# A change to a kernel

A Trainium2 kernel in raw Bass. Each change is traced through the code before it is run; then its result is given, and at the end why.

## The inputs

From the reference program:

~~~python
D_MODEL = 2048
BATCH = 1
SEQ = 256
DEPTH = 1
SGU_WIDTH = D_MODEL // 2
SGU_CHUNK = 128
SGU_GROUPS = 8
SGU_GROUP_DIM = SGU_WIDTH // SGU_GROUPS
HY_WIDTH = D_MODEL // 2
HY_ORDER = 2
HY_SHORT = 3
HY_EMB = 33
HY_BANDS = (HY_EMB - 1) // 2
HY_FILTER_HIDDEN = 64
HY_DIRS = 2
HY_DECAY_TARGET = 1e-2
HY_FAST_DECAY = 0.3
HY_SLOW_DECAY = 1.5
HY_FILTER_INIT_SCALE = 0.05
N_BRANCHES = 2
D_FF = 4 * D_MODEL
IN_WIDTH = 2 * SGU_WIDTH + (HY_ORDER + 1) * HY_WIDTH + N_BRANCHES * D_MODEL
N_MOD = 6
DEEPNORM_ALPHA = (2.0 * DEPTH) ** 0.25
DEEPNORM_BETA = (8.0 * DEPTH) ** -0.25
LN_EPS = 1e-5
DEPTH_2 = 2
PLE_DIM = 256
POOL_EXPAND = 2
E_POOL = POOL_EXPAND * D_MODEL
POOL_WINDOWS = (2, 4, 8, 16)
N_POOL_GROUPS = len(POOL_WINDOWS)
G_POOL = E_POOL // N_POOL_GROUPS
N_HEADS = D_MODEL // 128
Q_RANK = 512
KV_RANK = 512
NOPE_DIM = 128
ROPE_DIM = 64
V_DIM = 128
QK_DIM = NOPE_DIM + ROPE_DIM
E_MLA = N_HEADS * V_DIM
ROPE_THETA = 10000.0
Q_BLOCK = 128
NEG_INF = -1e30
def setup_inputs(seed=0):
    out = dict(first_inputs(seed))
    for name, value in second_inputs(seed + 1).items():
        if name != "x":
            out[name + "_2"] = value
    return out
def setup_inputs(seed=0):
    import zlib
    import numpy as np
    out = dict(_drawn_inputs(seed))
    spreads = {}
    factors = {'b_ada': 4.589,
     'b_in': 8.0,
     'sgu_ln_g': 8.0,
     'sgu_ln_b': 8.0,
     'sgu_b': 8.0,
     'hy_conv_b': 8.0,
     'hy_w1': 5.372,
     'hy_b1': 8.0,
     'hy_w2': 4.528,
     'hy_b2': 8.0,
     'hy_freq': 8.0,
     'hy_w3': 4.513,
     'b_o': 4.278,
     'b_m1': 8.0,
     'b_m2': 3.976,
     'post_norm_2': 2.74,
     'pool_scale_2': 3.306,
     'mla_q_norm_2': 5.577,
     'mla_kv_norm_2': 3.804,
     'ple_norm_2': 23.172}
    for name, (base, spread) in spreads.items():
        noise = np.random.default_rng([zlib.crc32(name.encode()), seed]).standard_normal(out[name].shape)
        drawn = base * np.exp(spread * noise) if base else spread * noise
        out[name] = __import__('jax').numpy.asarray(drawn.astype(out[name].dtype))
    for name, factor in factors.items():
        out[name] = (out[name] * factor).astype(out[name].dtype)
    return out
~~~

## The kernel

This version passes the check below. Parts that the changes do not touch are left out, as marked.

~~~python
from contextlib import ExitStack
import math
import numpy as np
import concourse.bass as bass
from concourse import mybir
from concourse.alu_op_type import AluOpType as ALU
F32 = mybir.dt.float32
F32R = mybir.dt.float32r
I32 = mybir.dt.int32
ACT = mybir.ActivationFunctionType
AX = mybir.AxisListType
ds = bass.ds
P = 128
S = 256
D = 2048
KT = D // P
W1 = D // 2
FF = 4 * D
CH = 512
# ... lines 20 to 26 left out
NOPE, ROPE, VD = 128, 64, 128
# ... lines 28 to 30 left out
HID = 64
# ... lines 32 to 39 left out
def tables():
# ... lines 41 to 44 left out
    tokens = np.concatenate([np.arange(0, S, 2), np.arange(1, S, 2)])
# ... lines 46 to 84 left out
        self.columns = False
# ... lines 86 to 123 left out
def rounds(eng, stage, body, last=False):
    n = stage.rounds
    end = n - 1 if last else n
# ... lines 127 to 132 left out
def block_kernel(nc, a, out):
    ctx = ExitStack()
    ST = stages()
# ... lines 136 to 138 left out
    def at(name, kb, shape, dt=F32):
        return nc.alloc_sbuf_tensor_at(name, [P, *shape], dt, offset=16512 + int(kb * KB))
# ... lines 141 to 143 left out
    res = at("res", 64, [2, D])
# ... lines 145 to 154 left out
    w3 = at("w3", 148, [4 * W1])
    w3_sum = at("w3_sum", 120, [2 * W1])
    feats = at("feats", 164, [S])
    w1 = at("w1", 165, [HID])
    w2 = at("w2", 165.25, [HID])
    hid_arg = at("hid_arg", 166, [S])
# ... lines 161 to 243 left out
    ident = at("ident", 202, [P])
# ... lines 245 to 269 left out
    lat_ss = at("lat_ss", 206.875, [3, 4])
    sm_max = at("sm_max", 206.75, [4, 2])
# ... lines 272 to 277 stand in the diff
    fm_ps = [ps[:, 4 + 2 * g:6 + 2 * g, :].rearrange("p a (b s) -> p (a b) s", s=S) for g in range(2)]
    xT_ps = [ps[:, 2 * g:2 + 2 * g, :].rearrange("p a (b s) -> p (a b) s", s=S) for g in range(2)]
# ... lines 280 to 285 left out
    half_used = sem("half_used")
# ... lines 287 to 297 left out
    hidden_in = sem("hidden_in")
    w3_in = sem("w3_in")
    matrices_in = sem("matrices_in")
    tables_in = sem("tables_in")
    sgu_turned = sem("sgu_turned")
    x_loaded = sem("x_loaded")
# ... lines 304 to 313 left out
    filt_mm = sem("filt_mm")
    filt_win = sem("filt_win")
    w3_ready = sem("w3_ready")
# ... lines 317 to 326 left out
    spec_stored = [sem(f"spec_stored{i}") for i in range(4)]
# ... lines 328 to 415 left out
    ADA_COLS = [0, 1, 3, 2, 4, 5]
# ... lines 417 to 420 left out
    def chunk_end(st, i, c):
        pattern = "".join(f + r for f, r in st.chunks[:c + 1])
        return st.half(i, pattern.rindex("w")) + 2
    def end(st):
        return chunk_end(st, st.rounds - 1, len(st.chunks) - 1)
# ... lines 426 to 429 left out
    def wait_spectra(eng):
        for slot in range(4):
            eng.wait_ge(spec_stored[slot], 16)
# ... lines 433 to 438 left out
    def first_half(q, c, half):
        return ST["first"].half(0, group_weights(q, c)) + half + 1
    def spec_bank(it, m):
        return 4 + 2 * m if it < 2 else 6
# ... lines 443 to 454 left out
    def cols(c):
        return slice(c * CH, (c + 1) * CH)
    def wait_chunk(eng, st, c, t):
        if c < 3:
            eng.wait_ge(half_used, chunk_end(st, c if st.rounds > 1 else 0, c if st.rounds == 1 else 0))
        elif t == 0:
            eng.wait_ge(first_done, 1 + [ST[name] for name in WIDE].index(st))
        else:
            eng.wait_ge(half_used, end(st))
    @block.sync
    def _(sync):
# ... lines 466 to 486 left out
        def by_chunk(w, q, col, kts=4, width=CH):
            return w.rearrange("(k p) n -> p k n", p=P)[:, kts * q:kts * (q + 1), ds(col, width)]
        w_ada = a["w_ada"][0].rearrange("(k p) n -> p k n", p=P)
        def ada(n, block_n):
            col = ADA_COLS[block_n] * D
# ... lines 492 to 617 left out
        for n in range(6):
            heads, part = (slice(8 * n, 8 * n + 8), slice(NOPE, QK)) if n < 2 else \
                (slice(4 * n - 8, 4 * n - 4), slice(0, NOPE))
            load(ST["w_uq"], 0, n, tuple(w_uq[:, k, heads, part] for k in range(4)))
        for n in range(8):
            heads, part = slice(n // 2 * 4, n // 2 * 4 + 4), slice(n % 2 * NOPE, n % 2 * NOPE + VD)
# ... lines 624 to 630 left out
        for c in range(3):
            sync.wait_ge(res_ready, RES_GATE[1] + c + 1)
            sync.dma_start(rows_out[:, :, cols(c)], res[:, :, cols(c)]).then_inc(out_stored, 16)
        for t in range(2):
            sync.wait_ge(res_ready, RES_GATE[1] + 4 + t)
            sync.dma_start(rows_out[:, t, cols(3)], res[:, t, cols(3)]).then_inc(out_stored, 16)
        sync.wait_ge(out_stored, 80)
    @block.gpsimd
    def _(pool):
        steps = [0]
        def then(ins):
            steps[0] += 1
            ins.then_inc(g_step, 1)
            pool.wait_ge(g_step, steps[0])
# ... lines 645 to 649 left out
        def start_acc(b):
# ... lines 651 to 653 left out
            col = ADA_COLS[b] * D
            pool.dma_start(buf[0:1, :], a["b_ada"][:, col:col + D]).then_inc(acc_ready[ADA_ACC[b]], 16)
        matrices = [
            (window[:], a["k_window"].rearrange("(t p) n -> p t n", p=P)),
            (dft[:, 0:2], a["k_dft"][0:2].rearrange("m (t p) n -> p m t n", p=P)),
# ... lines 659 to 673 stand in the diff
            b, o = n // 2, n % 2
            pool.dma_start(spec[:].rearrange("p a n -> p (a n)"), spec_dram[o, b]).then_inc(spec_in, 16)
# ... lines 676 to 703 left out
        pool.wait_ge(half_used, end(ST["mix"]))
        pool.wait_ge(mix_ready, 4)
        pool.dma_start(res[:], a["x"][0].rearrange("(t p) n -> p t n", p=P)).then_inc(x_again, 16)
        pool.wait_ge(normed_ready, 2)
        start_acc(5)
        def load_ln(c):
            for n, name in enumerate(("ln1_g", "ln1_b", "b_m2")):
                pool.dma_start(lnp[c % 2][:, n], a[name][0, cols(c)].partition_broadcast(P)).then_inc(ln_in[c % 2], 16)
# ... lines 712 to 718 left out
        pool.wait_ge(half_used, end(ST["m2"]))
# ... lines 720 to 726 left out
        pool.wait_ge(half_used, end(ST["pool_g"]))
        pool.dma_start(post_g[0][:], a["post_norm_2"][0].partition_broadcast(P)).then_inc(post_in[0], 16)
        pool.wait_ge(half_used, end(ST["gate0"]))
# ... lines 730 to 736 left out
    def _(pe):
        mm = nc.tensor.matmul
        def products(st, i, j, half, kt, hi, lo, banks, first, last, tiles=(0, 1)):
            slot = st.half_slot(j, half)
            pe.wait_ge(lo_split, st.half(i, j) + half + 1)
            for c in range(2):
# ... lines 743 to 745 left out
                for t in tiles:
                    bank = banks(c, t)
# ... lines 748 to 752 left out
            if 1 in tiles:
                ins.then_inc(half_used, 1)
# ... lines 755 to 826 left out
        def chunk_fm(st, i, c, m):
# ... lines 828 to 830 left out
            for kind in "".join(st.chunks[c]):
                if kind == "w":
                    for half in range(2):
                        slot = st.half_slot(j, half)
                        pe.wait_ge(lo_split, st.half(i, j) + half + 1)
                        for e in range(2):
                            k = kt + e
                            for ct in range(4):
                                wh, wl = (w[slot][:, e * CH + ct * P:e * CH + (ct + 1) * P] for w in (w_hi, w_lo))
                                to = ps[:, 2 * (m % 2) + ct // 2, ct % 2 * S:(ct % 2 + 1) * S]
                                mm(to, wl, x_hi[:, k, :], start=k == 0 and ct % 2 == 0, stop=False,
                                   skip_group_check=True)
                                mm(to, wh, x_hi[:, k, :], start=False, stop=False, skip_group_check=True)
                                ins = mm(to, wh, x_lo[:, k, :], start=False, stop=k == KT - 1,
                                         skip_group_check=True)
                        ins.then_inc(half_used, 1)
                        kt += 2
                j += 1
        def turn(g, src, q, slot=None):
# ... lines 850 to 852 left out
            for k in range(4):
                for t in range(2):
                    ins = nc.tensor.transpose(fm_ps[slot][:, k, t * P:(t + 1) * P],
                                              src[:, t, (4 * q + k) * P:(4 * q + k + 1) * P], ident[:])
            ins.then_inc(fm_full, 1)
        def turn_heads(g, q):
            pe.wait_ge(fm_empty, g - 1)
            for k in range(4):
                for t in range(2):
                    ins = nc.tensor.transpose(fm_ps[g % 2][:, k, t * P:(t + 1) * P],
                                              o_tm[:, 4 * q + k, t, :], ident[:])
            ins.then_inc(fm_full, 1)
        def ada_sum(b, bank):
            pe.wait_ge(ada_added, 16 * (b + 1))
            for k in range(KT):
                ins = mm(ps[:, bank, k:k + 1], acc[ADA_ACC[b]][:, k * P:(k + 1) * P], ones[:, 0:1],
                         start=True, stop=True)
            ins.then_inc(ada_summed, 1)
        pe.wait_ge(ident_in, 16)
# ... lines 872 to 877 stand in the diff
        def turn_vectors():
            pe.wait_ge(vectors_in, 16 * N_VECTORS)
            nc.tensor.transpose(ps[:, 3, 0:P], rows_a[:], ident[:])
            nc.tensor.transpose(ps[:, 3, P:2 * P], rows_b[:], ident[:])
            nc.tensor.transpose(ps[:, 3, 3 * P:3 * P + 120], rows_c[0:120, :], ident[0:120, 0:120])
            nc.tensor.transpose(ps[:, 3, 264:328], rows_d[0:64, :], ident[0:64, 0:64])
            pe.wait_ge(pos_ready, 1)
# ... lines 885 to 891 stand in the diff
            for k in range(4):
                for t in range(2):
                    ins = nc.tensor.transpose(xT_ps[q % 2][:, k, t * P:(t + 1) * P],
                                              res[:, t, (4 * q + k) * P:(4 * q + k + 1) * P], ident[:])
            ins.then_inc(fm_full, 1)
        def filter_product(it, d):
            o, c = it // 2, it % 2
            if it == 1:
                pe.wait_ge(spec_copied, 1 + d)
            elif it > 1:
# ... lines 902 to 909 stand in the diff
            for f in range(2):
                for t in range(2):
                    ins = mm(ps[:, spec_bank(it, m) + f, :], dft[:, m, t, f * P:(f + 1) * P],
                             (h_sum, h_dif)[m][:, t, :], start=t == 0, stop=t == 1)
            ins.then_inc(spec_mm, 1)
        def group_sum(q):
# ... lines 916 to 922 left out
            for n in range(8):
                ins = mm(ps[:, sum_bank(q), n:n + 1], group_acc[q % 2][:, n * P:(n + 1) * P], ones[:, 0:1],
# ... lines 925 to 927 left out
        def group_half(q, c, half, first=None, last=None):
            pe.wait_ge(fm_lo if half else h_lo, q + 1)
            products(st, 0, group_weights(q, c), half, 4 * q + 2 * half, x_hi, x_lo, pair(c),
                     q == 0 and half == 0 if first is None else first, q == 3 and half == 1 if last is None else last)
        def group_unit(q, c, first=None, last=None):
            group_half(q, c, 0, first, False if last is not None else None)
# ... lines 934 to 947 stand in the diff
        turn_x(1)
        spectrum(1, 0)
        turn_x(2)
# ... lines 951 to 959 stand in the diff
        group_half(0, 1, 1)
        group_half(0, 2, 0)
        spectrum(2, 1)
        group_half(0, 2, 1)
# ... lines 964 to 966 left out
        group_unit(1, 0)
        spectrum(3, 0)
        group_half(1, 1, 0)
        filter_product(3, 1)
        group_half(1, 1, 1)
        group_half(1, 2, 0)
        spectrum(3, 1)
        group_half(1, 2, 1)
        group_sum(2)
        for c in range(3):
            group_unit(2, c)
        group_unit(0, 3, True, True)
        group_sum(3)
        pe.wait_ge(mod_group, 4)
        group_unit(1, 3, True, False)
        for c in range(3):
            group_unit(3, c)
        st = ST["in_vu"]
        for n, j in enumerate(j for j, kind in enumerate(st.pattern) if kind == "w"):
            for half in range(2):
                products(st, 0, j, half, 4 * (2 + n) + 2 * half, x_hi, x_lo, pair(3), False, n + half == 2)
        st = ST["in_h"]
# ... lines 989 to 995 stand in the diff
                                                  ident[:])
                    ins.then_inc(sgu_turned, 1)
        pe.wait_ge(sgu_wT_out, 1)
        pe.wait_ge(vn_ready, 2)
        for t in range(2):
            for g in range(8):
                ins = mm(ps[:, 4 + 2 * t + g // 4, (g % 4) * P:(g % 4 + 1) * P], sgu_wT[:, g],
# ... lines 1003 to 1010 left out
        def turn_signal(n):
# ... lines 1012 to 1019 left out
            for t in range(2):
                for ct in range(4):
                    ins = nc.tensor.transpose(ps[:, 6 + t, ct * P:(ct + 1) * P], hy[b][:, 0, ct, t:S:2], ident[:])
            ins.then_inc(tm_full, 1)
        def forward(n):
# ... lines 1025 to 1030 left out
            for m in range(2):
                for t in range(2):
                    bank = ps[:, 4 + 2 * m + t, :]
                    mm(bank, dft_hi[:, m, t, 0:P], hy_lo[:, t, :], start=True, stop=False)
                    mm(bank, dft_hi[:, m, t, 0:P], hy_hi[:, t, :], start=False, stop=False)
                    ins = mm(bank, dft_lo[:, m, t, 0:P], hy_hi[:, t, :], start=False, stop=True)
            ins.then_inc(hy_f, 1)
        def inverse(n):
            pe.wait_ge(hy_split, 2 * n + 2)
            for ct in range(4):
                part = slice(ct * P, (ct + 1) * P)
                bank = ps[:, 4 + ct // 2, ct % 2 * S:(ct % 2 + 1) * S]
# ... lines 1043 to 1164 left out
        for layer in range(2):
# ... lines 1166 to 1198 left out
        for half in range(2):
            pe.wait_ge(lo_split, st.half(0, 0) + half + 1)
            slot = st.half_slot(0, half)
            for q in range(8):
                wh, wl = (w[slot][:, q * ROPE:(q + 1) * ROPE] for w in (w_hi, w_lo))
                k = 8 * half + q
                bank = ps[0:ROPE, 0, 0:S]
# ... lines 1206 to 1208 left out
            ins.then_inc(half_used, 1)
        def head_columns(st, n, m, hi, lo):
            for half in range(2):
# ... lines 1212 to 1221 left out
                ins.then_inc(half_used, 1)
# ... lines 1223 to 1250 left out
        def head_score(h):
# ... lines 1252 to 1256 left out
            for t in range(2):
                keys = slice(0, (t + 1) * P)
                bank = ps[:, 5, t * P:(2 * t + 1) * P]
# ... lines 1260 to 1269 left out
        def head_value(h):
# ... lines 1271 to 1280 left out
            mm(ps[:, 7, P:2 * P], pt[:, 2], v[:, 1], start=False, stop=True).then_inc(o_mm, 1)
# ... lines 1282 to 1332 left out
    def _(act):
        steps = [0]
        def then(ins):
            steps[0] += 1
            ins.then_inc(s_step, 1)
            act.wait_ge(s_step, steps[0])
# ... lines 1339 to 1341 left out
        def round_half(st, i, j, half):
# ... lines 1343 to 1345 left out
            if not isinstance(h, int) or h >= SLOTS:
                act.wait_ge(half_used, h - (SLOTS - 1))
            n = st.size // 2
            nc.scalar.copy(by_ktile(st, w_hi[st.half_slot(j, half)][:, 0:n]), raw_half(st, j, half)).then_inc(hi_split, 1)
        def run_at(st, i, hooks):
            n = 0
            for j, kind in enumerate(st.pattern):
                for half in range(2 if kind == "w" else 0):
                    if n in hooks:
                        hooks[n]()
                    round_half(st, i, j, half)
                    n += 1
            if n in hooks:
                hooks[n]()
        def run(st, i, hook, before=None, tail=None):
# ... lines 1361 to 1376 left out
        def direct(g, hi, scale=None, slot=None):
            act.wait_ge(fm_full, g + 1)
            bank = fm_ps[g % 2 if slot is None else slot]
            if scale is None:
                ins = nc.scalar.copy(hi, bank)
            else:
                for k in range(4):
                    ins = nc.scalar.activation(hi[:, k], bank[:, k], ACT.Copy, scale=scale[:, k:k + 1])
            ins.then_inc(direct_hi, 1)
        def direct_affine(g, q, scale, bias):
# ... lines 1387 to 1389 left out
            for k in range(2):
                n = 4 * q + k
                ins = nc.scalar.activation(y_fm[q % 2][:, k], fm_ps[g % 2][:, k], ACT.Identity, scale=scale[:, n:n + 1],
# ... lines 1393 to 1397 left out
        def affine(scale, bias, q):
            def read(k, o, i):
                n = 4 * q + k
                if bias is None:
                    return nc.scalar.activation(o, i, ACT.Copy, scale=scale[:, n:n + 1])
                return nc.scalar.activation(o, i, ACT.Identity, scale=scale[:, n:n + 1], bias=bias[:, n:n + 1])
            return read
        def rows(name):
# ... lines 1406 to 1414 stand in the diff
            (rows_a[96:128, :], rows("ple_norm_2")), (pos_i[0:2, :], rows("positions_2")),
            (rows_b[0:32, :], rows("pool_scale_2")), (rows_b[32:36, :], rows("mla_q_norm_2")),
# ... lines 1417 to 1419 left out
            (rows_c[0:24, :], rows("b_in")[2 * W1 // P:5 * W1 // P]),
# ... lines 1421 to 1424 left out
        ]
        assert len(vectors) == N_VECTORS
# ... lines 1427 to 1433 stand in the diff
        nc.scalar.activation(sig_c[:], ps[:, 4, 0:KT], ACT.Sigmoid).then_inc(c_sig, 1)
        act.wait_ge(rows_zeroed, 1)
        for dst, src in vectors[0:4]:
# ... lines 1437 to 1442 stand in the diff
        def x_turned(q):
            act.wait_ge(fm_full, q + 1)
            nc.scalar.copy(xT[:, 4 * q:4 * q + 4, :], xT_ps[q % 2]).then_inc(fm_empty, 1)
        def spectrum_out(it, m):
            act.wait_ge(spec_mm, 2 * it + m + 1)
            bank = spec_bank(it, m)
            nc.scalar.copy(spec_out[it][:, 2 * m:2 * m + 2], ps[:, bank:bank + 2, :]).then_inc(spec_copied, 1)
        def spectrum_store(it):
            act.wait_ge(spec_copied, 2 * it + 2)
            act.dma_start(spec_dram[it // 2, it % 2], spec_out[it][:].rearrange("p a n -> p (a n)")) \
                .then_inc(spec_stored[it], 16)
        def group_hi(q, half):
# ... lines 1455 to 1457 left out
            for k in (2 * half, 2 * half + 1):
                n = 4 * q + k
                ins = nc.scalar.activation(y_fm[q % 2][:, k], xT[:, n], ACT.Identity, scale=mod[:, 1, n:n + 1],
# ... lines 1461 to 1463 left out
            part = slice(2 * half, 2 * half + 2)
            nc.scalar.copy(x_hi[:, 4 * q + 2 * half:4 * q + 2 * half + 2], y_fm[q % 2][:, part]) \
                .then_inc(fm_hi if half else h_hi, 1)
        st = ST["first"]
# ... lines 1468 to 1475 stand in the diff
        x_turned(2)
# ... lines 1477 to 1484 stand in the diff
        spectrum_out(2, 1)
        group_hi(1, 0)
        group_hi(1, 1)
        group_round(1, 1)
        group_round(1, 2)
        spectrum_out(3, 0)
        group_round(2, 0)
# ... lines 1492 to 1494 left out
        for q, c in ((2, 1), (2, 2), (0, 3)):
            group_round(q, c)
        act.wait_ge(half_used, first_half(0, 3, 1))
        nc.scalar.copy(part_u[:], ps[:, 6:8, :]).then_inc(part_kept, 1)
        group_round(1, 3)
        group_hi(3, 0)
        group_hi(3, 1)
        for c in range(3):
            group_round(3, c)
        def gelu(n):
            act.wait_ge(pair_empty, n + 1)
            part = vu[:, n // 2, :, (n % 2) * CH:(n % 2 + 1) * CH]
            nc.scalar.activation(part, part, ACT.Gelu).then_inc(gelu_done, 1)
# ... lines 1508 to 1511 left out
        def round_dft(m):
            act.wait_ge(fm_lo, 4)
            if m:
# ... lines 1515 to 1522 stand in the diff
        def conv_center(n):
            act.wait_ge(half_used, chunk_end(ST["in_h"], n // 2, n % 2) if n < 4 else chunk_end(ST["in_h2"], 0, n - 4))
            act.wait_ge(pair_empty, 4 + n)
            if n >= 2:
                act.wait_ge(conv_done, n - 1)
            if n == 0:
                act.wait_ge(fm_full, 4)
                wait_spectra(act)
            z = z_fm[n % 2]
            for ct in range(4):
                ins = nc.scalar.activation(z[:, ct], ps[:, 2 * (n % 2) + ct // 2, ct % 2 * S:(ct % 2 + 1) * S],
                                           ACT.Identity, bias=conv_column("z", n, ct))
            ins.then_inc(pair_empty, 1)
            act.wait_ge(pair_empty, 5 + n)
            for ct in range(4):
                ins = nc.scalar.activation(hy[n // 3][:, n % 3, ct], z[:, ct], ACT.Identity,
                                           scale=conv_column("w", n, ct, 1), bias=conv_column("b", n, ct))
            ins.then_inc(z_fm_ready, 1)
        def sgu_std(i, c):
# ... lines 1542 to 1551 stand in the diff
                nc.scalar.activation(rstd[:, 0], rstd[:, 0], ACT.Sqrt).then_inc(std_ready, 1)
        st = ST["in_h"]
# ... lines 1554 to 1686 left out
        def pool_sigmoid(i, c):
            n = i * 2 + c
            act.wait_ge(half_used, chunk_end(ST["pool_g"], i, 2 * c + 1))
# ... lines 1690 to 1693 left out
            for t in range(2):
                ins = nc.scalar.activation(pool_gate[:, t], ps[:, 2 + t, :], ACT.Sigmoid,
                                           scale=rms[:, RMS_X2, 2, t:t + 1])
# ... lines 1697 to 1727 left out
        def proj_copy(layer, n):
# ... lines 1729 to 1731 left out
            act.wait_ge(half_used, st.half(0, n // 2) + n % 2 + 1)
            nc.scalar.copy(proj[layer][:, :, cols(n)], ps[:, 2 * (m % 2):2 * (m % 2) + 2, :]).then_inc(pair_empty, 1)
# ... lines 1734 to 1738 left out
        def gate_sigmoid(layer, c, tiles=(0, 1)):
# ... lines 1740 to 1744 left out
            else:
                act.wait_ge(half_used, chunk_end(st, c, 0))
            if c >= 2:
                act.wait_ge(res_ready, RES_GATE[layer] + c - 1)
            for t in tiles:
                ins = nc.scalar.activation(gate_sig_tm[c % 2][:, t], pair_bank(m, t), ACT.Sigmoid,
                                           scale=rms[:, RMS_H[layer], 2, t:t + 1])
# ... lines 1752 to 1782 left out
        def rope_sines():
            act.wait_ge(angles, 1)
            for table in (rope_cos, rope_sin):
                nc.scalar.activation(table[:], table[:], ACT.Sin).then_inc(sines, 1)
# ... lines 1787 to 1815 left out
        def tokens_out(st, n, m, to, c):
            act.wait_ge(half_used, chunk_end(st, 0, n))
            nc.scalar.copy(to[:, :, cols(c)], ps[:, 2 * (m % 2):2 * (m % 2) + 2, :]).then_inc(pair_empty, 1)
        def heads_out(st, n, m, to, c):
            act.wait_ge(half_used, chunk_end(st, 0, n))
# ... lines 1821 to 1869 left out
        def mla_sigmoid(c):
            st, m = ST["mla_g"], 103 + c
            act.wait_ge(half_used, chunk_end(st, 0, c))
            if c:
                act.wait_ge(o_gated, c)
            for t in range(2):
                ins = nc.scalar.activation(mla_sig[c][:, t], pair_bank(m, t), ACT.Sigmoid,
                                           scale=rms[:, RMS_H2, 2, t:t + 1])
# ... lines 1878 to 1898 left out
    def _(dve):
        steps = [0]
        tt, tsc, stt = nc.vector.tensor_tensor, nc.vector.tensor_scalar, nc.vector.scalar_tensor_tensor
        def then(ins):
            steps[0] += 1
            ins.then_inc(v_step, 1)
            dve.wait_ge(v_step, steps[0])
# ... lines 1906 to 1914 left out
        def run_at(st, i, hooks, ada=None):
            n = n_a = 0
            for j, kind in enumerate(st.pattern):
                if kind == "a":
                    block_n, kk = ada(i, n_a)
                    add_ada(st, i, j, block_n, kk)
                    n_a += 1
                for half in range(2 if kind == "w" else 0):
                    if n in hooks:
                        hooks[n]()
                    rest_half(st, i, j, half)
                    n += 1
            if n in hooks:
                hooks[n]()
        def add_ada(st, i, j, block_n, kk):
# ... lines 1930 to 1936 left out
            stt(out=buf[:], in0=raw[st.slot(j)][:], scalar=cond[:, ds(kk, 1)], in1=buf[:], op0=ALU.mult,
                op1=ALU.add).then_inc(ada_added, 1)
# ... lines 1939 to 1957 left out
        def direct_rest(g, d, hi, lo, scale=None):
            dve.wait_ge(direct_hi, d + 1)
            bank = fm_ps[g % 2]
            if scale is None:
                ins = tt(lo, bank, hi.bitcast(F32), ALU.subtract)
            else:
                for k in range(4):
                    ins = stt(out=lo[:, k], in0=bank[:, k], scalar=scale[:, k:k + 1], in1=hi[:, k].bitcast(F32),
# ... lines 1966 to 1973 left out
        def vectors_turned():
            dve.wait_ge(setup_tr, 1)
            nc.vector.tensor_copy(pos[:], ps[:, 3, 2 * P:2 * P + 2])
            nc.vector.tensor_copy(fm_a[:], ps[:, 3, 0:P])
            nc.vector.tensor_copy(fm_c[:], ps[:, 3, 3 * P:3 * P + 120])
            nc.vector.tensor_copy(fm_d[:], ps[:, 3, 264:296])
            nc.vector.tensor_copy(fm_e[:, 0], ps[:, 3, 296:296 + KT])
            tsc(fm_e[:, 1], ps[:, 3, 296 + KT:328], 1.0, None, ALU.add)
            nc.vector.tensor_copy(fm_b[:], ps[:, 3, P:2 * P]).then_inc(vectors_out, 1)
            dve.wait_ge(vectors_out, 1)
        def sine_arg(buf, n, k):
            then(tsc(n, buf, INV_2PI, MAGIC, ALU.mult, ALU.add))
            then(tsc(n, n, MAGIC, None, ALU.subtract))
            for c in TWO_PI:
                then(stt(out=buf, in0=n, scalar=-c, in1=buf, op0=ALU.mult, op1=ALU.add))
# ... lines 1989 to 1994 stand in the diff
            sine_arg(hid_arg[0:HID, :], hid_n[0:HID, :], layer).then_inc(hid_red, 1)
        def filter_part(it, d):
            dve.wait_ge(filt_mm, 2 * it + d + 1)
# ... lines 1998 to 2008 stand in the diff
            for t in range(2):
                then(tsc(rope_sin[:, t], freq[:], pos[:, t:t + 1], None, ALU.mult))
            then(sine_arg(rope_sin[:], ang_n[:], 0))
            then(tsc(rope_cos[:], rope_sin[:], math.pi / 2, None, ALU.add))
            sine_arg(rope_cos[:], ang_n[:], 0).then_inc(angles, 1)
        def add_first(q, u):
            st, j = ST["first"], group_ada(q, u)
            dve.wait_ge(raw_full[st.slot(j)], st.landed(0, j))
            if u:
                dve.wait_ge(ada_added, 8 * q + u)
            elif q >= 2:
                dve.wait_ge(group_summed, q - 1)
            buf = group_acc[q % 2]
            for e in range(2):
                part = raw[st.slot(j)][:, e * 2 * CH:(e + 1) * 2 * CH]
                gain = cond[:, 2 * u + e:2 * u + e + 1]
                if u + e == 0:
                    ins = tsc(buf[:], part, gain, None, ALU.mult)
                else:
                    ins = stt(out=buf[:], in0=part, scalar=gain, in1=buf[:], op0=ALU.mult, op1=ALU.add)
                if e == 0:
                    then(ins)
            ins.then_inc(ada_added, 1)
        def group_scale(q):
            dve.wait_ge(group_summed, q + 1)
            part = slice(4 * q, 4 * q + 4)
            tt(mod[:, 0:2, part], ps[:, sum_bank(q), 0:8].rearrange("p (b k) -> p b k", b=2), fm_e[:, :, part], ALU.add) \
                .then_inc(mod_group, 1)
        def group_lo(q, half):
            dve.wait_ge(fm_hi if half else h_hi, q + 1)
            part = slice(4 * q + 2 * half, 4 * q + 2 * half + 2)
# ... lines 2040 to 2043 left out
        def group_start(q):
            add_first(q, 0)
            group_scale(q - 1)
# ... lines 2047 to 2070 stand in the diff
        filter_part(2, 0)
        add_first(1, 3)
        group_rest(0, 2)
        add_first(1, 4)
        add_first(1, 5)
        filter_part(2, 1)
        group_rest(1, 0)
        add_first(1, 6)
        add_first(1, 7)
        group_start(2)
        filter_part(3, 0)
        group_rest(1, 1)
        add_first(2, 2)
        add_first(2, 3)
        group_rest(1, 2)
        add_first(2, 4)
        add_first(2, 5)
        filter_part(3, 1)
        group_rest(2, 0)
        add_first(2, 6)
        add_first(2, 7)
        group_start(3)
        group_rest(2, 1)
        add_first(3, 2)
        add_first(3, 3)
        group_rest(2, 2)
        add_first(3, 4)
        group_rest(0, 3)
        add_first(3, 5)
        add_first(3, 6)
        add_first(3, 7)
# ... lines 2102 to 2107 left out
        def out_of_pair(done, m, out_):
            dve.wait_ge(half_used, done)
# ... lines 2110 to 2113 left out
            bank = 2 * m if m < 4 else 2 * (m % 2)
# ... lines 2115 to 2118 left out
            tt(out_, ps[:, bank:bank + 2, :], bias, ALU.add).then_inc(pair_empty, 1)
        def vu_out(m):
            done = first_half(3, m, 1) if m < 3 else end(ST["in_vu"])
            if m == 2:
                dve.wait_ge(spec_stored[1], 16)
            out_of_pair(done, m, vu[:, m // 2, :, (m % 2) * CH:(m % 2 + 1) * CH])
        def conv_sides(n):
            dve.wait_ge(z_fm_ready, n + 1)
            z, to = z_fm[n % 2], hy[n // 3]
            col = n % 3 * (W1 // P) + n // 3 * 4
            for tap in (0, 2):
                for ct in range(4):
                    o, i = to[:, n % 3, ct], z[:, ct]
                    o, i = (o[:, 1:S], i[:, 0:S - 1]) if tap == 0 else (o[:, 0:S - 1], i[:, 1:S])
                    w = CONV["w"] + 24 * tap + col + ct
                    ins = stt(out=o, in0=i, scalar=fm_c[:, w:w + 1], in1=o, op0=ALU.mult, op1=ALU.add)
                if tap == 0:
                    then(ins)
            ins.then_inc(conv_done, 1)
        def gate_out_(n):
            if n >= 2:
                dve.wait_ge(gate_stored[n % 2], 16 * (n // 2))
            out_of_pair(chunk_end(ST["in_g"], n // 2, n % 2), 10 + n, gate_out[n % 2][:])
        def split_dft(m):
            dve.wait_ge(spec_mm, 8)
            dve.wait_ge(dft_round, m // 2 + 1)
            part = slice(0, S if m else P)
            tt(dft_lo[:, m:m + 2, :, part], dft[:, m:m + 2, :, part], dft_hi[:, m:m + 2, :, part].bitcast(F32),
               ALU.subtract).then_inc(dft_split, 1)
        run_at(ST["in_vu"], 0, {0: lambda: vu_out(0), 2: lambda: vu_out(1), 4: lambda: (split_dft(0), vu_out(2))},
# ... lines 2149 to 2154 left out
        def sgu_norm():
            dve.wait_ge(gelu_done, 2)
            for t in range(2):
                moments(vu[:, 0], W1, t)
            tsc(rstd[:, 0], mv[:, :, 1], LN_EPS, None, ALU.add).then_inc(var_ready, 1)
        def sgu_scaled(t):
            if t == 0:
                dve.wait_ge(std_ready, 1)
                then(nc.vector.reciprocal(rstd[:, 1], rstd[:, 0]))
                dve.wait_ge(sgu_consts, 32)
            v = vu[:, 0, t]
# ... lines 2166 to 2173 stand in the diff
            for t in range(2):
                dve.wait_ge(sgu_mm, t + 1)
                for g in range(8):
                    u = vu[:, 1, t, g * P:(g + 1) * P]
                    ins = stt(out=u, in0=ps[:, 4 + 2 * t + g // 4, (g % 4) * P:(g % 4 + 1) * P],
                              scalar=fm_b[:, COL["sgu_b"] + g:COL["sgu_b"] + g + 1], in1=u, op0=ALU.add, op1=ALU.mult)
            ins.then_inc(sgu_out, 1)
        def in_h2(i, c):
            conv_sides(3 + c)
# ... lines 2183 to 2185 left out
        def even_and_odd(n):
# ... lines 2187 to 2189 left out
            tt(hy_re[:, 0], ps[:, 4, :], odd[:, 0], ALU.add)
            then(tt(hy_re[:, 1], ps[:, 4, :], odd[:, 0], ALU.subtract))
            tt(ps[:, 4, :], ps[:, 6, :], odd[:, 1], ALU.add)
# ... lines 2193 to 2200 left out
        def multiply_im(n):
# ... lines 2202 to 2206 left out
            tt(k_im, k_im, hy_tmp[:], ALU.add).then_inc(hy_prod, 1)
# ... lines 2208 to 2219 left out
        def regate(n):
# ... lines 2221 to 2226 left out
            for ct in range(4):
                y, col = hy[b][:, 0, ct], COL["skip"] + 8 * o + 4 * b + ct
# ... lines 2229 to 2260 left out
        def mix_out(i, branch):
            n = i % 2
            dve.wait_ge(half_used, chunk_end(ST["mix"], 0, 2 * i + branch))
# ... lines 2264 to 2269 left out
            else:
                tt(mix_b[:], banks, gate_in[n][:, 1], ALU.mult).then_inc(pair_empty, 1)
                dve.wait_ge(pair_empty, 18 + 2 * i + 2)
                tt(mixed[n][:], mixed[n][:], mix_b[:], ALU.add).then_inc(mix_ready, 1)
# ... lines 2274 to 2348 left out
        def copy_pair(st, i, c, slot, to, free=None):
            dve.wait_ge(half_used, chunk_end(st, i, c))
# ... lines 2351 to 2369 left out
        def first_norm():
# ... lines 2371 to 2376 left out
            tsc(mod[:, 3], ps[:, 0, 0:KT], 1.0, None, ALU.add).then_inc(mod_ready, 1)
# ... lines 2378 to 2380 left out
            tt(mod[:, 5], mod[:, 5], mod[:, 2], ALU.add).then_inc(mod_ready, 1)
# ... lines 2382 to 2412 left out
        def ff_prepare(c):
# ... lines 2414 to 2421 left out
            tt(part, part, wide(shift), ALU.add).then_inc(prep_done, 1)
# ... lines 2423 to 2465 left out
        def pool_u_out(n):
            dve.wait_ge(half_used, chunk_end(ST["pool_u"], n // 2, n % 2))
# ... lines 2468 to 2488 left out
        def x2_out(n):
# ... lines 2490 to 2494 left out
            tt(part, part, wide(ln2_b[:, cols(n)]), ALU.add).then_inc(res_ready, 1)
# ... lines 2496 to 2591 left out
        def gate_add(layer, c, tiles=(0, 1)):
# ... lines 2593 to 2596 left out
            tt(res[:, part, cols(c)], res[:, part, cols(c)], gated, ALU.add).then_inc(res_ready, 1)
# ... lines 2598 to 2640 left out
        def latent_in(which):
            dve.wait_ge(half_used, chunk_end(ST["mla_in"], 0, which))
# ... lines 2643 to 2684 left out
        def w_uq_hook(i, c):
            if c == 0:
                dve.wait_ge(half_used, end(ST["k_pe"]))
# ... lines 2688 to 2790 left out
~~~

## The check

Each version is built for the chip and then run in the instruction-level simulator with its race detector on. The run must end, and the outputs must be finite and agree with the reference within bounds. A version can fail by a data race, a semaphore race, a deadlock, NaN or inf, wrong values, a read of memory that it has not written, or a refusal by the build. The simulator fills memory that was never written with NaN and refuses most reads of bytes that still belong to an earlier tile.

## Change 1, to the kernel above

~~~diff
--- before.py
+++ after.py
@@ -272,6 +272,8 @@
     sm_sum = at("sm_sum", 206.78125, [4, 2])
     sm_inv = at("sm_inv", 206.8125, [4, 2])
     hid_cols = at("hid_cols", 206.9375, [3])
+    hid_rows = at("hid_rows", 168, [HID])
+    hid_neg = at("hid_neg", 169, [S])
     COL = dict(pool_scale=0, q_norm=32, kv_norm=36, sgu_b=40, c=48, ln1_g=64, ln1_b=80, skip=100)
     CONV = dict(z=0, w=24, b=96)
     ps = ctx.enter_context(nc.psum_tensor("ps", [P, 8, CH], F32))
@@ -659,15 +661,18 @@
         ]
         for dst, src in matrices:
             pool.dma_start(dst, src).then_inc(matrices_in, 16)
-        pool.wait_ge(w3_in, 16)
-        pool.dma_start(res[:], a["x"][0].rearrange("(t p) n -> p t n", p=P)).then_inc(x_loaded, 16)
+        pool.wait_ge(w3_in, 64)
+        x_rows = a["x"][0].rearrange("(t p) n -> p t n", p=P)
+        for c in range(4):
+            pool.dma_start(res[:, :, cols(c)], x_rows[:, :, cols(c)]).then_inc(x_loaded, 16)
         pool.wait_ge(filt_mm, 8)
         start_acc(2)
         pool.wait_ge(group_summed, 4)
         start_acc(3)
-        pool.wait_ge(half_used, first_half(3, 1, 1))
+        pool.wait_ge(half_used, end(ST["in_vu"]))
         pool.dma_start(sgu_raw[:], a["sgu_w"][0].rearrange("g q p -> q g p")).then_inc(tables_in, 16)
         pool.dma_start(dft[:, 2:4], a["k_dft"][2:4].rearrange("m (t p) n -> p m t n", p=P)).then_inc(tables_in, 16)
+        pool.wait_ge(half_used, chunk_end(ST["in_h"], 0, 0))
         pool.dma_start(sgu_g[:], a["sgu_ln_g"][0].partition_broadcast(P)).then_inc(sgu_consts, 16)
         pool.dma_start(sgu_b[:], a["sgu_ln_b"][0].partition_broadcast(P)).then_inc(sgu_consts, 16)
         def load_spec(n):
@@ -872,6 +877,7 @@
         pe.wait_ge(c_in, 16)
         nc.tensor.transpose(ps[:, 4, 0:KT], c_rows[0:KT, :], ident[0:KT, 0:KT]).then_inc(c_turned, 1)
         pe.wait_ge(hidden_in, 96)
+        nc.tensor.transpose(ps[0:HID, 1, 0:3], hid_rows[0:3, :], ident[0:3, 0:3])
         mm(ps[0:HID, 0, 0:S], w1[0:EMB, :], feats[0:EMB, :], start=True, stop=True).then_inc(hid_mm, 1)
         pe.wait_ge(hid_sin, 1)
         mm(ps[0:HID, 0, 0:S], w2[0:HID, :], hid_arg[0:HID, :], start=True, stop=True).then_inc(hid_mm, 1)
@@ -885,7 +891,7 @@
             nc.tensor.transpose(ps[:, 3, 2 * P:2 * P + 2], pos_f[0:2, :], ident[0:2, 0:2]).then_inc(setup_tr, 1)
         def turn_x(q):
             if q == 0:
-                pe.wait_ge(x_loaded, 16)
+                pe.wait_ge(x_loaded, 64)
                 pe.wait_ge(vectors_out, 1)
             if q >= 2:
                 pe.wait_ge(fm_empty, q - 1)
@@ -902,8 +908,14 @@
                 pe.wait_ge(spec_copied, 2 * it + d)
             for t in range(2):
                 col = o * W1 + c * CH
-                part = w3[0:HID, 2 * W1 + col:2 * W1 + col + CH] if d else w3_sum[0:HID, col:col + CH]
-                ins = mm(ps[:, spec_bank(it, d) + t, :], hid_arg[0:HID, t * P:(t + 1) * P], part, start=True, stop=True)
+                bank, tokens = ps[:, spec_bank(it, d) + t, :], slice(t * P, (t + 1) * P)
+                bwd = w3[0:HID, 2 * W1 + col:2 * W1 + col + CH]
+                if it == 0:
+                    mm(bank, hid_arg[0:HID, tokens], w3[0:HID, 0:CH], start=True, stop=False)
+                    ins = mm(bank, (hid_neg if d else hid_arg)[0:HID, tokens], bwd, start=False, stop=True)
+                else:
+                    part = bwd if d else w3_sum[0:HID, col:col + CH]
+                    ins = mm(bank, hid_arg[0:HID, tokens], part, start=True, stop=True)
             ins.then_inc(filt_mm, 1)
         def spectrum(it, m):
             pe.wait_ge(filt_win, 2 * it + m + 1)
@@ -934,14 +946,15 @@
             group_half(q, c, 1, False if first is not None else None, last)
         pe.wait_ge(hid_sin, 2)
         pe.wait_ge(cond_ready, 1)
-        pe.wait_ge(w3_ready, 2)
+        pe.wait_ge(w3_in, 64)
         pe.wait_ge(ones_set, 2)
-        pe.wait_ge(matrices_in, 32)
         filter_product(0, 0)
         filter_product(0, 1)
+        pe.wait_ge(matrices_in, 32)
         spectrum(0, 0)
         turn_vectors()
         spectrum(0, 1)
+        pe.wait_ge(w3_ready, 2)
         filter_product(1, 0)
         filter_product(1, 1)
         turn_x(0)
@@ -951,9 +964,8 @@
         turn_x(3)
         group_sum(0)
         spectrum(1, 1)
-        group_half(0, 0, 0)
+        group_unit(0, 0)
         filter_product(2, 0)
-        group_half(0, 0, 1)
         spectrum(2, 0)
         group_half(0, 1, 0)
         filter_product(2, 1)
@@ -989,7 +1001,7 @@
         for i in range(2):
             for c in range(2):
                 chunk_fm(st, i, c, 4 + 2 * i + c)
-                if i + c == 0:
+                if 2 * i + c == 1:
                     pe.wait_ge(tables_in, 32)
                     for g in range(8):
                         ins = nc.tensor.transpose(ps[:, 4 + g // 4, (g % 4) * P:(g % 4 + 1) * P], sgu_raw[:, g],
@@ -1406,9 +1418,8 @@
             return a[name].rearrange("a (k p) -> (a k) p", p=P)
         soon = [
             (feats[0:EMB, :], a["k_feats"], hidden_in), (w1[0:EMB, :], a["hy_w1"][0], hidden_in),
-            (w2[0:HID, :], a["hy_w2"][0], hidden_in), (hid_cols[0:HID, 0:1], a["hy_b1"].rearrange("a k -> k a"), hidden_in),
-            (hid_cols[0:HID, 1:2], a["hy_b2"].rearrange("a k -> k a"), hidden_in),
-            (hid_cols[0:HID, 2:3], a["hy_freq"].rearrange("a k -> k a"), hidden_in),
+            (w2[0:HID, :], a["hy_w2"][0], hidden_in), (hid_rows[0:1, :], a["hy_b1"], hidden_in),
+            (hid_rows[1:2, :], a["hy_b2"], hidden_in), (hid_rows[2:3, :], a["hy_freq"], hidden_in),
         ]
         vectors = [
             (rows_a[0:64, :], rows("b_m1")), (rows_a[64:96, :], rows("pre_norm_2")),
@@ -1427,7 +1438,9 @@
         act.dma_start(ident[:], a["k_ident"]).then_inc(ident_in, 16)
         for dst, src, done in soon:
             act.dma_start(dst, src).then_inc(done, 16)
-        act.dma_start(w3[0:HID, :], a["hy_w3"][0]).then_inc(w3_in, 16)
+        for part in range(4):
+            columns = slice(part * W1, (part + 1) * W1)
+            act.dma_start(w3[0:HID, columns], a["hy_w3"][0][:, columns]).then_inc(w3_in, 16)
         act.wait_ge(ones_set, 1)
         nc.scalar.activation(warm[:], ones[:], ACT.Sigmoid)
         act.wait_ge(c_turned, 1)
@@ -1437,6 +1450,8 @@
             act.dma_start(dst, src).then_inc(vectors_in, 16)
         for layer in range(2):
             act.wait_ge(hid_red, layer + 1)
+            if layer:
+                nc.scalar.activation(hid_neg[0:HID, :], hid_arg[0:HID, :], ACT.Sin, scale=-1.0)
             nc.scalar.activation(hid_arg[0:HID, :], hid_arg[0:HID, :], ACT.Sin).then_inc(hid_sin, 1)
         for dst, src in vectors[4:]:
             act.dma_start(dst, src).then_inc(vectors_in, 16)
@@ -1468,8 +1483,8 @@
         def group_round(q, c):
             round_unit(st, 0, group_weights(q, c))
         spectrum_out(0, 0)
+        group_round(0, 0)
         spectrum_out(0, 1)
-        group_round(0, 0)
         x_turned(0)
         x_turned(1)
         spectrum_out(1, 0)
@@ -1477,8 +1492,10 @@
         x_turned(3)
         group_hi(0, 0)
         group_hi(0, 1)
+        group_round(0, 1)
         spectrum_out(1, 1)
-        group_round(0, 1)
+        spectrum_store(0)
+        spectrum_store(1)
         group_round(0, 2)
         spectrum_out(2, 0)
         group_round(1, 0)
@@ -1515,8 +1532,7 @@
                 act.wait_ge(tables_in, 32)
             part = slice(0, S if m else P)
             nc.scalar.copy(dft_hi[:, m:m + 2, :, part], dft[:, m:m + 2, :, part]).then_inc(dft_round, 1)
-        run_at(ST["in_vu"], 0, {0: lambda: spectrum_store(1), 2: lambda: (gelu(0), spectrum_store(0)),
-                                4: lambda: (gelu(1), spectrum_store(2), round_dft(0), gelu(2), spectrum_store(3))})
+        run_at(ST["in_vu"], 0, {2: lambda: gelu(0), 4: lambda: (gelu(1), round_dft(0), gelu(2))})
         def conv_column(name, n, ct, tap=0):
             col = CONV[name] + 24 * tap + n % 3 * (W1 // P) + n // 3 * 4 + ct
             return fm_c[:, col:col + 1]
@@ -1542,10 +1558,12 @@
             n = 2 * i + c
             if n == 0:
                 gelu(3)
-                round_dft(2)
+                spectrum_store(2)
+                spectrum_store(3)
             else:
-                if n == 1:
+                if n == 2:
                     sgu_wT_copy()
+                    round_dft(2)
                 conv_center(n - 1)
             if n == 1:
                 act.wait_ge(var_ready, 1)
@@ -1989,6 +2007,8 @@
             return tsc(buf, buf, SIN_MAX, -SIN_MAX, ALU.min, ALU.max)
         def hidden(layer):
             dve.wait_ge(hid_mm, layer + 1)
+            if layer == 0:
+                then(nc.vector.tensor_copy(hid_cols[0:HID, :], ps[0:HID, 1, 0:3]))
             bias = hid_cols[0:HID, layer:layer + 1]
             freq = hid_cols[0:HID, 2:3]
             then(tsc(hid_arg[0:HID, :], ps[0:HID, 0, 0:S], bias, freq, ALU.add, ALU.mult))
@@ -1998,11 +2018,13 @@
             if it:
                 dve.wait_ge(spec_mm, 2 * it + d - 1)
             c, bank = it % 2, spec_bank(it, d)
+            if it + d == 0:
+                dve.wait_ge(matrices_in, 32)
             tt((h_sum, h_dif)[d][:], ps[:, bank:bank + 2, :], window[:, :, c * CH:(c + 1) * CH], ALU.mult).then_inc(filt_win, 1)
         def filter_weights():
-            dve.wait_ge(w3_in, 16)
-            fwd, bwd = w3[0:HID, 0:2 * W1], w3[0:HID, 2 * W1:4 * W1]
-            tt(w3_sum[0:HID, :], fwd, bwd, ALU.add).then_inc(w3_ready, 1)
+            dve.wait_ge(w3_in, 64)
+            fwd, bwd = w3[0:HID, CH:2 * W1], w3[0:HID, 2 * W1 + CH:4 * W1]
+            tt(w3_sum[0:HID, CH:], fwd, bwd, ALU.add).then_inc(w3_ready, 1)
             dve.wait_ge(w3_ready, 1)
             tt(bwd, fwd, bwd, ALU.subtract).then_inc(w3_ready, 1)
         def rope_angles():
@@ -2047,24 +2069,24 @@
             add_first(q, 1)
             group_lo(q - 1, 0)
             group_lo(q - 1, 1)
+        add_first(0, 0)
         hidden(0)
-        add_first(0, 0)
+        add_first(0, 1)
         hidden(1)
-        add_first(0, 1)
-        filter_weights()
         add_first(0, 2)
         add_first(0, 3)
         filter_part(0, 0)
-        filter_part(0, 1)
+        filter_weights()
         positions()
         add_first(0, 4)
-        vectors_turned()
+        filter_part(0, 1)
         add_first(0, 5)
         group_rest(0, 0)
+        vectors_turned()
+        add_first(0, 6)
         filter_part(1, 0)
+        add_first(0, 7)
         filter_part(1, 1)
-        add_first(0, 6)
-        add_first(0, 7)
         group_start(1)
         group_rest(0, 1)
         add_first(1, 2)
@@ -2166,8 +2188,8 @@
             then(tsc(v, v, mv[:, t, 0:1], rstd[:, 1, t:t + 1], ALU.subtract, ALU.mult))
             then(tt(v, v, sgu_g[:], ALU.mult))
             tt(v, v, sgu_b[:], ALU.add).then_inc(vn_ready, 1)
-        run_at(ST["in_h"], 0, {4: lambda: vu_out(3), 6: lambda: split_dft(2), 8: sgu_norm, 12: lambda: conv_sides(0)}, lambda i, n: (2, 4 + n))
-        run_at(ST["in_h"], 1, {0: lambda: sgu_scaled(0), 4: lambda: conv_sides(1), 8: lambda: sgu_scaled(1),
+        run_at(ST["in_h"], 0, {4: lambda: vu_out(3), 8: sgu_norm, 12: lambda: conv_sides(0)}, lambda i, n: (2, 4 + n))
+        run_at(ST["in_h"], 1, {0: lambda: sgu_scaled(0), 4: lambda: conv_sides(1), 6: lambda: split_dft(2), 8: lambda: sgu_scaled(1),
                                12: lambda: conv_sides(2)}, lambda i, n: (2, 8 + n))
         def sgu_gate():
             dve.wait_ge(gelu_done, 4)
~~~

### Trace

1. Hunks in order.
 - New `hid_rows` (168, 256 bytes) and `hid_neg` (169, 1 KiB).
 - Pool: `w3_in` wait 64; x loads in four pieces (`x_loaded`); later gate for `sgu_raw` and `dft[2:4]`; another gate before `sgu_g` and `sgu_b`.
 - PE: transpose of `hid_rows` into bank 1.
 - PE: `x_loaded` wait 64.
 - PE: `filter_product` with it 0 sums two matmuls.
 - PE: `w3_ready` and `matrices_in` waits move.
 - PE: `group_unit(0, 0)` comes before `filter_product(2, 0)`.
 - PE: SGU transposes move to after chunk (0,1).
 - ACT: bias rows loaded as rows; w3 loaded in four pieces; `hid_neg` sine; `group_round` moves; spectrum stores 0 and 1 earlier, 2 and 3 later; `round_dft(2)` moves to n == 2.
 - DVE: `hid_cols` copy; `matrices_in` wait; `filter_weights` narrowed; reordered setup; `split_dft(2)` moves to round 1.

2. New space. w3 spans 148 to 164, feats ends at 165, w1 and w2 end at 165.5, and hid_arg spans 166 to 167. `hid_rows` takes 168 to 168.25 and `hid_neg` 169 to 170. Neighbours declared in lines 161 to 243 are left out, so overlap there cannot be settled. No printed tensor overlaps.

3. Bias path. Three one-row DMAs replace three column DMAs, so `hidden_in` still receives 6 x 16 = 96. The old `rearrange("a k -> k a")` shows a [1,64] shape, which matches `hid_rows[0:1, :]`. PE has waited `ident_in` 16 and `hidden_in` 96. The transpose takes a [3,64] input and a 3x3 identity and gives [64,3] in `ps[0:HID, 1, 0:3]`. The next matmul increments `hid_mm`; the Trainium skill's TensorE page says matmuls complete in program order, so `hid_mm` 1 covers the transpose. DVE copies inside `then(...)`, which waits before `bias` is read. `hid_cols` has a writer before its first read.

4. w3 counts. Four DMAs of 1024 columns cover 4096 columns and give 64. Pool, PE and DVE all wait for 64, the full total, so no partial count is trusted. `x_loaded` likewise reaches 64.

5. `filter_product(0, d)`. col is 0. For d=0 the bank gets h·w3[0:512] + h·w3[2048:2560]. For d=1 the second operand is `hid_neg`, which gives the difference. start=True then start=False on the same full bank is one accumulation group. Does `filter_weights` corrupt the raw columns? It now writes only `w3[0:HID, 2 * W1 + CH:4 * W1]` and `w3_sum[0:HID, CH:]`, so columns 2048 to 2560 stay raw. For it=1, col is 512 and reads start at the converted columns, behind `w3_ready` 2. For it=2, col is 1024, also converted.

6. `hid_neg` write. ACT runs Sin with scale -1 from `hid_arg` into `hid_neg`, then Sin in place on `hid_arg`, and only the second increments `hid_sin`. The skill's PSUM page calls ScalarE strict FIFO, and the kernel elsewhere posts one increment on the last of several activations (`conv_center`), so `hid_sin` 2 covers `hid_neg` for PE. Is the in-place write ordered after the first instruction's read? There is no wait between them. The streams run in order on one engine, so elements are read before the later instruction writes them; values are sound. `filter_weights` does place `wait_ge(w3_ready, 1)` between a read and a later overwrite on DVE, so a stricter detector would flag this pair. The stale case that the VectorE page measures is read-after-write, which this is not. Some doubt remains.

7. `matrices_in`. Two DMAs give 32. `window` is read by DVE, whose old cover was PE's wait through `filt_mm`. `if it + d == 0: dve.wait_ge(matrices_in, 32)` restores it, and PE waits before `spectrum(0, 0)` reads `dft`.

8. Startup cycle test.
 - DVE: adds 0 to 3 with `hidden`, part (0,0), weights, positions, add 4, part (0,1), add 5, `group_rest(0, 0)`, `vectors_turned`.
 - PE: products (0,0) and (0,1); `spectrum(0, 0)` needs `filt_win` 1; `turn_vectors` needs `pos_ready`; `spectrum(0, 1)` needs `filt_win` 2; then `w3_ready` 2, product (1,0) and product (1,1).
 - ACT: spectrum (0,0), `group_round(0, 0)`, spectrum (0,1).
 `group_rest(0, 0)` needs only `spec_mm` 1 and raw data. `filter_product(1, 1)` needs `spec_copied` 2, which ACT reaches after rounding. No cycle. The relative order of adds and rests is the old one, so raw slots are freed in the same order.

9. `add_first(0, 0)` now precedes `hidden(0)` and reads `cond`. The lines that make `cond` are left out. `hidden(0)`'s internal waits no longer sit in between, so a wait next to the write of `cond` is needed; it cannot be checked.

10. `group_sum(0)` may now run beside `filter_part(1, 1)`, since add (0,7) comes earlier. That part reads banks 6 and 7. Could `sum_bank(0)` lie there? In the passing code `spectrum(1, 1)` overwrites 6 and 7 with only a `filt_win` wait, met before `group_scale(0)` reads the sum, so the sum cannot live there. `filter_part(1, 0)`, on banks 4 and 5, still precedes add (0,7).

11. Middle. ACT does `group_round(0, 1)` before `spectrum_out(1, 1)`, and its halves 2 and 3 may need `half_used` 1 and 2 if slots are few. PE now runs all of `group_unit(0, 0)` before waiting `spec_copied` 4 in `filter_product(2, 0)`, so both increments precede that wait. `group_unit(0, 0)` needs `fm_lo` 1 from `group_start(1)`, which needs `group_hi(0, 1)`, earlier on ACT. The chain closes.

12. Stores. Each `spec_stored[i]` still gets 16 once. Stores 2 and 3 go out at n == 0, and `wait_spectra(act)` comes in `conv_center(0)` at n == 1, after them. `vu_out(2)` waits `spec_stored[1]`, now issued earlier.

13. SGU. PE transposes into banks 4 and 5 after chunk (0,1). ACT copies at n == 2 together with `round_dft(2)`, then runs `conv_center(1)`, which already needs chunk (0,1). DVE waits for `conv_center(1)` at half 4 and does `split_dft(2)` at half 6, so `dft_round` 2 is already met. `conv_center(0)` now runs before `sgu_raw` is read; the addresses are left out, so overlap with z or hy is open. `sgu_consts` 32 is waited in round 1, after chunk (0,0).

14. Weighing. Counts, arithmetic and cycles close. Open points are the unwaited in-place sine pair, `cond`, and the unseen addresses; none is a shown failure. The riskiest new access is PE's read of `hid_neg`, closed by `pe.wait_ge(hid_sin, 2)` behind an in-order ScalarE. The forecast is a pass, with a data race as the main alternative.

Verdict before the run: it passes the check (chance of passing: 60 in 100).

### Result

The version passed the check. It also gave the right result on a Trainium2 chip.

## Why change 1 passed

A near version failed with a data race:

~~~text
RaceCondition: Single-core race (core 0)
READ(window_73) without proper synchronization with prior op WRITE(window_73) that updates matrices_in to 16, but this READ only waited on matrices_in >= 0. The prior op is SDMA packets on SWDGE queue 0 (qPoolDynamic) engines 0,1,2,3,4,5,6,7,8,9,10,11,12,13,14,15 (#0 on engine 0).
Prior Instruction I-2038 :  PL DMACopy out=[dt.float32@window_73_set:[[2048, 128], [1024, 2], [1, 1024]]] in=[dt.float32@in_k_window_set:[[1024, 128], [131072, 2], [1, 1024]]] queue=qPoolDynamic mode=Copy oob_is_err=True cce_op=AluOpType.bypass single_packet=False ant_dge_precooked=False  update:S[matrices_in]+=16
[cut]
~~~

From that version to this one:

~~~diff
--- before.py
+++ after.py
@@ -1544,6 +1544,4 @@
             if n == 0:
                 act.wait_ge(fm_full, 4)
-                act.wait_ge(spec_stored[0], 16)
-            if n == 1:
                 wait_spectra(act)
             z = z_fm[n % 2]
@@ -2021,4 +2019,6 @@
                 dve.wait_ge(spec_mm, 2 * it + d - 1)
             c, bank = it % 2, spec_bank(it, d)
+            if it + d == 0:
+                dve.wait_ge(matrices_in, 32)
             tt((h_sum, h_dif)[d][:], ps[:, bank:bank + 2, :], window[:, :, c * CH:(c + 1) * CH], ALU.mult).then_inc(filt_win, 1)
         def filter_weights():
~~~

The easiest place to break is DVE's read of `window` in `filter_part(0, 0)`. In the kernel before the change, PE ran `pe.wait_ge(matrices_in, 32)` ahead of `filter_product(0, 0)`. DVE's wait on `filt_mm` therefore came after both loads had landed. Change 1 moves that PE wait below `filter_product(0, 1)`, so the first two increments of `filt_mm` no longer say anything about the `window` DMA.

The added `if it + d == 0:` with `dve.wait_ge(matrices_in, 32)` gives DVE its own order. One wait is enough, because every later `filter_part` follows on the same engine. The two loads of `window` and `dft[:, 0:2]` add 16 each, so 32 is the full total. The DMA page of the Trainium skill says that only the full count means all data landed. PE's moved wait still stands ahead of `spectrum(0, 0)`, which reads `dft`.

The near version lacks that DVE wait. It also differs in `conv_center`, where ACT waits for only `spec_stored[0]` at n == 0 and for all the spectra at n == 1; those lines touch neither `window` nor `matrices_in`. Its message names a read of `window_73` that "only waited on matrices_in >= 0" against the Pool DMACopy that raises `matrices_in` to 16. The printed part of the message shows no reading instruction, but the only printed read of `window` is the `tt` in `filter_part`, and the repair puts its wait directly ahead of the first one.

The trace in hindsight. The forecast was right. Step 7 decided it: it saw that the old cover went through `filt_mm` and named the DVE line that restores it. Step 14 nevertheless ranked `hid_neg` as the riskiest access, although the near run failed on `window`. Step 8's "`group_rest(0, 0)` needs only `spec_mm` 1 and raw data" rests on a body that is left out. Steps 2, 9 and 13 also met left-out lines and left address overlap and `cond` open. The pass settles these in the simulator: no race was reported there or on step 6's in-place sine pair. The chip run gave the right result; it shows no general rule for that unwaited pair.

To carry over. When a semaphore wait moves later on one engine, check every other engine that relied on it through a chain such as `matrices_in` to `filt_mm`, and see that each, before its first read, either still waits for an increment made behind the moved wait or gets its own wait.
